# A change to a kernel

A Trainium2 kernel in Tile for eight cores. Each change is traced through the code before it is run; then its result is given, and at the end why.

## The inputs

From the reference program:

~~~python
D_MODEL = 1024
BATCH = 1
SEQ = 512
DEPTH = 2
GRID_W = 64
CTX_LEN = 256
HG_WIDTH = D_MODEL // 2
HG_HEADS = HG_WIDTH // 128
HG_DK = HG_WIDTH // HG_HEADS
HG_DV = HG_DK
ML_WIDTH = D_MODEL - HG_WIDTH
ML_HEADS = 4
ML_DK = ML_WIDTH // ML_HEADS // 2
ML_DV = ML_WIDTH // ML_HEADS
ML_CONV = 3
MIX_WIDTH = HG_WIDTH + ML_WIDTH
PROJ_DIM = 5 * HG_WIDTH + 2 * ML_HEADS * ML_DK + 2 * ML_WIDTH + 4 * ML_HEADS
CHUNK = 64
D_FF = 2816
N_EXPERTS = 8
TOP_K = 2
D_EXPERT = D_FF // TOP_K
DEEPNORM_ALPHA = (2 * DEPTH) ** 0.25
DEEPNORM_BETA = (8 * DEPTH) ** -0.25
LN_EPS = 1e-5
RMS_EPS = 1e-6
kernel_name = "hgrn2_mlstm_hybrid_dit_moe"
_drawn_inputs = setup_float32
def setup_float32(seed: int = 0) -> dict:
    key = jax.random.key(0)
    ks = jax.random.split(key, 24)
    nrm = jax.random.normal
    f32 = jnp.float32
    n_dense = (DEPTH + 1) // 2
    n_moe = DEPTH // 2
    d_in = D_MODEL ** -0.5
    ig_b = 0.1 * nrm(ks[10], (DEPTH, 2, 1, ML_HEADS), f32)
    fg_b = jnp.linspace(3.0, 6.0, ML_HEADS, dtype=f32) + 0.1 * nrm(ks[11], (DEPTH, 2, 1, ML_HEADS), f32)
    return {
        "x": nrm(ks[0], (BATCH, SEQ, D_MODEL), f32),
        "c": nrm(ks[1], (BATCH, D_MODEL), f32),
        "ctx": nrm(ks[2], (BATCH, CTX_LEN, D_MODEL), f32),
        "c_ctx": nrm(ks[3], (D_MODEL,), f32),
        "w_ada": 0.5 * d_in * nrm(ks[4], (DEPTH, D_MODEL, 6 * D_MODEL), f32),
        "b_ada": 0.02 * nrm(ks[5], (DEPTH, 6 * D_MODEL), f32),
        "w_in": d_in * nrm(ks[6], (DEPTH, D_MODEL, PROJ_DIM), f32),
        "ml_conv_w": (ML_CONV ** -0.5) * nrm(ks[7], (DEPTH, ML_CONV, 2 * ML_HEADS * ML_DK), f32),
        "ml_conv_b": 0.02 * nrm(ks[8], (DEPTH, 2 * ML_HEADS * ML_DK), f32),
        "hg_lower_bound": 0.1 * nrm(ks[9], (DEPTH, 2, HG_WIDTH), f32),
        "ml_gate_bias": jnp.concatenate([ig_b, fg_b], axis=2),
        "hg_norm": 1.0 + 0.05 * nrm(ks[12], (DEPTH, HG_HEADS, HG_DV), f32),
        "ml_norm": 1.0 + 0.05 * nrm(ks[13], (DEPTH, ML_HEADS, ML_DV), f32),
        "w_out": DEEPNORM_BETA * (MIX_WIDTH ** -0.5) * nrm(ks[14], (DEPTH, MIX_WIDTH, D_MODEL), f32),
        "ln_g": 1.0 + 0.05 * nrm(ks[15], (DEPTH, 2, D_MODEL), f32),
        "ln_b": 0.02 * nrm(ks[16], (DEPTH, 2, D_MODEL), f32),
        "ffn_w_gate_up": d_in * nrm(ks[17], (n_dense, D_MODEL, 2 * D_FF), f32),
        "ffn_w_down": DEEPNORM_BETA * (D_FF ** -0.5) * nrm(ks[18], (n_dense, D_FF, D_MODEL), f32),
        "router_w": d_in * nrm(ks[19], (n_moe, D_MODEL, N_EXPERTS), f32),
        "router_b": 0.01 * nrm(ks[20], (n_moe, N_EXPERTS), f32),
        "moe_w_gate_up": d_in * nrm(ks[21], (n_moe, N_EXPERTS, D_MODEL, 2 * D_EXPERT), f32),
        "moe_w_down": DEEPNORM_BETA * (D_EXPERT ** -0.5) * nrm(ks[22], (n_moe, N_EXPERTS, D_EXPERT, D_MODEL), f32),
    }
def setup_float32(seed=0):
    import zlib
    import numpy as np
    out = dict(_drawn_inputs(seed))
    spreads = {}
    factors = {'ctx': 6.237,
     'c_ctx': 4.363,
     'b_ada': 4.366,
     'ml_conv_b': 8.0,
     'hg_lower_bound': 23.779,
     'hg_norm': 8.0,
     'ml_norm': 8.0,
     'router_b': 47.431}
    for name, (base, spread) in spreads.items():
        noise = np.random.default_rng([zlib.crc32(name.encode()), seed]).standard_normal(out[name].shape)
        drawn = base * np.exp(spread * noise) if base else spread * noise
        out[name] = __import__('jax').numpy.asarray(drawn.astype(out[name].dtype))
    for name, factor in factors.items():
        out[name] = (out[name] * factor).astype(out[name].dtype)
    return out
def setup_inputs():
    return {k: jnp.asarray(v).astype(jnp.bfloat16) for k, v in setup_float32(0).items()}
~~~

## The kernel

This version passes the check below. Parts that the changes do not touch are left out, as marked.

~~~python
import contextlib
import ml_dtypes
import numpy as np
import concourse.bass as bass
import concourse.tile as tile
from concourse import mybir
F32 = mybir.dt.float32
BF = mybir.dt.bfloat16
U8 = mybir.dt.uint8
ALU = mybir.AluOpType
AF = mybir.ActivationFunctionType
RG = [list(range(8))]
ALPHA = 4.0 ** 0.25
LN_EPS = 1e-5
RMS_EPS = 1e-6
T = 768
LN32 = float(np.log(32.0))
MASKED = (1, 2, 4, 8)
SCAN = (
# ... lines 20 to 45 stand in the diff
    mybir.EngineType.PE,
    mybir.EngineType.Activation,
    mybir.EngineType.DVE,
    mybir.EngineType.Pool,
    mybir.EngineType.SP,
}
DIRECT = (16, 32, 64)
def input_shard_spec():
    return {
        "w_ada": (None, None, ("core_a", "core_b", "hbm")),
        "b_ada": (None, ("core_a", "core_b", "hbm")),
        "hg_lower_bound": (None, "hbm", ("core_a", "core_b")),
        "ml_gate_bias": (None, "hbm", None, ("core_a", "core_b")),
        "moe_w_gate_up": (None, ("core_a", "core_b", "hbm"), None, None),
        "moe_w_down": (None, ("core_a", "core_b", "hbm"), None, None),
    }
def _consts(nc):
    eye = np.eye(128, dtype=np.float32)
    own = np.zeros((128, 128), np.float32)
    part = 0
    for nts in ((0, 1), (2, 3, 4, 5)):
        for ab in range(2):
            for nt in nts:
                for q in range(8):
                    own[part, 16 * nt + 8 * ab + (7 - q if ab else q)] = 1.0
                    part += 1
    gath = np.zeros((2, 128, 128), np.float32)
    for r in range(8):
        for ab in range(2):
            for q in range(8):
                n = 127 - 8 * r - q if ab else 8 * r + q
                gath[0, 16 * r + 8 * ab + q, n] = 1.0
                gath[1, 16 * r + 8 * ab + q, 127 - n] = 1.0
    perm = np.stack([np.stack([eye, gath[0]], 1), np.stack([eye[::-1], gath[1]], 1)]).astype(ml_dtypes.bfloat16)
    fixed = np.stack([eye, own], 1).astype(ml_dtypes.bfloat16)
    i = np.arange(128)
    masks = [np.eye(128, dtype=np.uint8)]
    for h in MASKED + DIRECT:
        same = (i[:, None] // (2 * h)) == (i[None, :] // (2 * h))
        jf = (i[:, None] % (2 * h)) < h
        isec = (i[None, :] % (2 * h)) >= h
        masks.append((same & jf & isec).astype(np.uint8))
    masks = masks[:5] + [masks[5] | masks[6] | masks[7]]
    masks = np.stack(masks, 1)
    upper = (i[:, None] <= i[None, :]).astype(np.float32)
    neg = np.where(i[:, None] <= i[None, :], 0.0, -1e30).astype(np.float32)
    sel = np.zeros((8, 128, 8), np.float32)
    for p in range(8):
        sel[p, :, p] = 1.0
    qs = np.ones((128, 1), np.float32)
    qs[:64] = 0.125
    f32c = np.concatenate([eye, upper, neg, qs], 1)
    dsel = np.zeros((2, 128, 2), np.float32)
    dsel[0, :, 0] = 1.0
# ... lines 100 to 108 left out
def kernel(tc, ins, outs):
# ... lines 110 to 119 left out
    with es:
        P1 = es.enter_context(tc.tile_pool(name="consts", bufs=1))
# ... lines 122 to 129 left out
        V, S, G, TE, SP = nc.vector, nc.scalar, nc.gpsimd, nc.tensor, nc.sync
# ... lines 131 to 141 left out
        def vcopy(o, i):
            V.tensor_copy(o, i)
        def scopy(o, i):
# ... lines 145 to 149 left out
        S.dma_start(out=vrA[0:8, :], in_=ins["c"][0].rearrange("(k p) -> k p", p=128))
        fx = P1.tile([128, 2, 128], BF, name="fx")
        SP.dma_start(out=fx[:], in_=c_fixed[:, :, :])
        S.dma_start(out=vrA[16:28, :], in_=ins["b_ada"][:, :].rearrange("l (k p) -> (l k) p", p=128))
# ... lines 154 to 161 left out
        S.dma_start(out=pm4[:], in_=c_perm[bass.ds(d, 1), :, :, :].rearrange("o p x f -> (o p) x f"))
        perms, idb, ownp = (pm4[:, 0, :], pm4[:, 1, :]), fx[:, 0, :], fx[:, 1, :]
        vrB = P1.tile([90, 128], BF, name="vrB")
        G.dma_start(out=vrB[0:32, :], in_=ins["ln_g"][:, :, :].rearrange("l i (k p) -> (l i k) p", p=128))
        G.dma_start(out=vrB[32:64, :], in_=ins["ln_b"][:, :, :].rearrange("l i (k p) -> (l i k) p", p=128))
        G.dma_start(out=vrB[64:72, :], in_=ins["hg_norm"][:, :, :].rearrange("l h p -> (l h) p"))
        G.dma_start(out=vrB[72:80, :], in_=ins["ml_norm"][:, :, :].rearrange("l h p -> (l h) p"))
        G.dma_start(out=vrB[80:82, :], in_=ins["hg_lower_bound"][:, 0, :])
        cw = ins["ml_conv_w"][:, :, :].rearrange("l t (s c) -> (l t) s c", s=2)
        cb = ins["ml_conv_b"][:, :].rearrange("l (s c) -> l s c", s=2)
        G.dma_start(out=vrB[82:88, :].rearrange("r (s c) -> r s c", s=2), in_=cw[:, :, bass.ds(64 * h, 64)])
        G.dma_start(out=vrB[88:90, :].rearrange("r (s c) -> r s c", s=2), in_=cb[:, :, bass.ds(64 * h, 64)])
        ds2 = P1.tile([128, 2], F32, name="ds2")
        G.dma_start(out=ds2[:], in_=c_dsel[bass.ds(d, 1), :, :].rearrange("o p f -> (o p) f"))
# ... lines 176 to 179 left out
        def load_a(l, after=None):
# ... lines 181 to 186 left out
        def load_b(l, wA, wV, after=None):
# ... lines 188 to 201 left out
        def load_g(l, after=None):
# ... lines 203 to 217 left out
        def load_ffn(c, after=None):
# ... lines 219 to 232 left out
        def warm(func, src):
            dm = A.tile([1, 1], F32, name="dm", tag="dm", bufs=4)
            S.activation(dm[:], src, func, bias=epsc[0:1, 0:1], scale=0.0)
# ... lines 236 to 241 left out
        S.activation(sg[:], pva[:, 0:16], AF.Tanh, scale=0.5)
        V.tensor_scalar(sg[:], sg[:], 0.5, 0.5, ALU.mult, ALU.add)
# ... lines 244 to 252 left out
        def mods_send(l):
# ... lines 254 to 259 left out
            V.tensor_tensor(
# ... lines 261 to 263 left out
                ALU.add,
# ... lines 265 to 275 left out
            (recv,) = cc.sems
            inc = cc.remote_dma_broadcast_einops(malls[0][:], mrow0[:], remote_sem=recv, repeat="R p f -> S p R f")
            lwa = load_a(0, mrow0[0:1, 0:1])
            cc.wait_inc(recv, inc, acquire=[malls[0][:]])
        cf = P1.tile([128, 385], F32, name="cf")
        G.dma_start(out=cf[:], in_=c_f32[:, :])
        idf, upper, negm = cf[:, 0:128], cf[:, 128:256], cf[:, 256:384]
        mk = P1.tile([128, 6, 128], U8, name="mk")
        G.dma_start(out=mk[:], in_=c_mask[:, :, :])
        load_b(0, *lwa, malls[0][0:1, 0, 0:1])
        xo = A.tile([96, 1024], BF, name="xo", tag="xo")
        row = 0
        for name, nt in (("ctx", 2), ("x", 4)):
            for off in (8 * pid, (7 - pid) * 8 + 64):
                G.dma_start(
                    out=xo[row : row + 8 * nt, :],
                    in_=ins[name][0].rearrange("(t r) f -> t r f", t=nt)[:, bass.ds(off, 8), :],
                )
                row += 8 * nt
        wG = load_g(0)
        selt = P1.tile([128, 8], F32, name="selt")
        rb = P1.tile([128, 8], BF, name="rb")
        rw = P1.tile([128, 8, 8], BF, name="rw")
        wada.append(chunk("wada1"))
        SP.dma_start(
            out=wada[1][:].rearrange("p (k n) -> p k n", k=8), in_=ins["w_ada"][1].rearrange("(k p) n -> p k n", p=128)
        )
        SP.dma_start(out=selt[:], in_=c_sel[bass.ds(pid, 1), :, :].rearrange("o e f -> (o e) f"))
        SP.dma_start(out=rb[:], in_=ins["router_b"][0].partition_broadcast(128))
        SP.dma_start(out=rw[:], in_=ins["router_w"][0].rearrange("(k p) e -> p k e", p=128))
        wO = load_o(0)
        ffn = [load_ffn(c) for c in range(3)]
        def mcol(l, c, m, k):
            return modc[l][:, c, 8 * m + k : 8 * m + k + 1]
        def mbc(l, c, m, k0, k1, n):
            return modc[l][:, c, 8 * m + k0 : 8 * m + k1].unsqueeze(2).to_broadcast([128, k1 - k0, n])
        hT = A.tile([128, 8, T], BF, name="hT", tag="hT")
        mods_recv(0)
        gbf = P1.tile([128, 2, 2], F32, name="gbf")
        vc = P1.tile([128, 90], F32, name="vc")
        rwf = P1.tile([128, 8, 8], F32, name="rwf")
        upb = P1.tile([128, 128], BF, name="upb")
        oml1 = P1.tile([128, 1], F32, name="oml1")
        kfc = P1.tile([128, 2, 4], F32, name="kfc")
        for x, v in enumerate((-0.25, 0.25, 0.5, 0.5)):
            V.memset(kfc[:, 0, x : x + 1], v)
        hnorm = P1.tile([128, 16], F32, name="hnorm")
        tapc = P1.tile([128, 2, 3], F32, name="tapc")
        tapt = P1.tile([128, 2, 3], F32, name="tapt")
        def column_consts():
            pvc = lv("pvc")
            mm(pvc[:, 0:90], vrB[:], idb[0:90, 0:90], True, True)
            V.tensor_copy(vc[:], pvc[:, 0:90])
# ... lines 329 to 340 stand in the diff
            G.tensor_copy(rwf[:], rw[:])
            G.tensor_copy(upb[:], upper)
            S.activation(oml1[:], oml1[:], AF.Tanh, scale=0.5)
            G.tensor_scalar(oml1[:], oml1[:], 0.5, 0.5, ALU.mult, ALU.add)
            for x, (m_, a_) in enumerate(((-0.25, 0.0), (0.25, 0.0), (0.5, 0.0), (-0.5, 1.0))):
                G.tensor_scalar(kfc[:, 1, x : x + 1], oml1[:], m_, a_, ALU.mult, ALU.add)
            G.tensor_scalar_mul(hnorm[:], vc[:, 64:80], 0.5)
        xrt = A.tile([128, 8, 96], F32, name="xres", tag="xres", bufs=2)
        ho0 = A.tile([128, 8, 96], BF, name="ho", tag="ho")
        xres, ho = xrt[:], ho0[:]
        def own_tokens():
            for half in range(2):
                pxo = ps("pxo")
                for k in range(4):
                    mm(pxo[:, 96 * k : 96 * k + 96], xo[:, 512 * half + 128 * k : 512 * half + 128 * k + 128], ownp[0:96, 0:96], True, True)
# ... lines 356 to 365 stand in the diff
            G.tensor_tensor(ho0[:, :, a:b], tv, mbc(0, c, 0, 0, 8, b - a), ALU.add)
        def lncol(l, i):
            o = (l * 2 + i) * 8
            return vc[:, o : o + 8], vc[:, 32 + o : 40 + o]
        gpr = {}
        def fold(l, i, l2, m_shift, m_scale):
            g, b = lncol(l, i)
            t = P1.tile([128, 2, 2, 8], F32, name=f"gpr{l}{i}")
            G.tensor_tensor(
                t[:, :, 0, :], modc[l2][:, :, 8 * m_scale : 8 * m_scale + 8], g.unsqueeze(1).to_broadcast([128, 2, 8]), ALU.mult
            )
            G.tensor_tensor(
                t[:, :, 1, :], modc[l2][:, :, 8 * m_scale : 8 * m_scale + 8], b.unsqueeze(1).to_broadcast([128, 2, 8]), ALU.mult
            )
            G.tensor_tensor(t[:, :, 1, :], t[:, :, 1, :], modc[l2][:, :, 8 * m_shift : 8 * m_shift + 8], ALU.add)
            gpr[l, i] = t
        def layer_norm(xr, pv, l, m, i, nctx, ntok):
            u = A.tile([128, 8, 96], F32, name="u", tag="t3a")
            ub = A.tile([128, 8, 96], BF, name="ub", tag="mqk")
            us = A.tile([128, 8, 96], BF, name="us", tag="mkT")
            pst = ps("pst")
            for half in range(2):
                k0, k1 = 4 * half, 4 * half + 4
                if nctx:
                    V.tensor_tensor(u[:, k0:k1, 0:nctx], pv[half][:, :, 0:nctx], mbc(l, 1, m, k0, k1, nctx), ALU.mult)
                V.tensor_tensor(
                    u[:, k0:k1, nctx:ntok], pv[half][:, :, nctx:ntok], mbc(l, 0, m, k0, k1, ntok - nctx), ALU.mult
                )
                uv = u[:, k0:k1, 0:ntok]
                V.scalar_tensor_tensor(uv, xr[:, k0:k1, 0:ntok], ALPHA, uv, ALU.mult, ALU.add)
                G.tensor_copy(ub[:, k0:k1, 0:ntok], uv)
                S.activation(us[:, k0:k1, 0:ntok], uv, AF.Square)
            for half in range(2):
                for c, src in ((0, ub), (1, us)):
                    for k in range(4 * half, 4 * half + 4):
                        mm(
                            pst[:, 128 * c : 128 * c + ntok],
                            onesb[:],
                            src[:, k, 0:ntok],
                            c == 0 and k == 0,
                            k == 7,
                            skip_group_check=True,
                        )
            if i == 0:
                busy(8, 512)
            st3 = A.tile([128, 3, 96], F32, name="st3", tag="st3")
            mu, rs, t0 = (st3[:, x, 0:ntok] for x in range(3))
            V.tensor_scalar_mul(mu, pst[:, 0:ntok], 1.0 / 1024)
            V.tensor_tensor(t0, mu, mu, ALU.mult)
            V.scalar_tensor_tensor(t0, pst[:, 128 : 128 + ntok], 1.0 / 1024, t0, ALU.mult, ALU.subtract)
            S.activation(t0, t0, AF.Sqrt, bias=epsc[:, 0:1])
            if (l, i) != (1, 1):
                warm(AF.Tanh, t0[0:1, 0:1])
# ... lines 419 to 434 left out
        def modulated(nt, l, i, nctx, ntok, dt, tag):
# ... lines 436 to 439 left out
            if nctx:
                tmc = A.tile([128, 8, 32], F32, name="tmc", tag="ktok")
                G.tensor_tensor(tmc[:], nt[:, :, 0:nctx], cols(1, 0, 0, 8, nctx), ALU.mult)
                G.tensor_tensor(hm[:, :, 0:nctx], tmc[:], cols(1, 1, 0, 8, nctx), ALU.add)
# ... lines 444 to 446 left out
            V.tensor_tensor(hm[:, 0:5, nctx:ntok], tmp[:], cols(0, 1, 0, 5, nx), ALU.add)
            for k in range(5, 8):
                S.activation(
                    hm[:, k, nctx:ntok],
                    nt[:, k, nctx:ntok],
                    AF.Identity,
                    bias=t[:, 0, 1, k : k + 1],
                    scale=t[:, 0, 0, k : k + 1],
                )
            return hm
        def affine(nt, l, i, ntok):
# ... lines 458 to 461 left out
            G.tensor_tensor(xv, xv, b.unsqueeze(2).to_broadcast([128, 8, ntok]), ALU.add)
            return x2
        xg = None
        for l in range(2):
# ... lines 466 to 472 left out
            GM = ((0, 3), (3, 6)) if l == 0 else ((2, 4), (4, 6))
# ... lines 474 to 487 left out
            def settle(k, part):
# ... lines 489 to 491 left out
                if l:
                    (vcopy if on_v else scopy)(o, i)
                elif on_v:
                    V.tensor_scalar(o, i, mcol(0, 1 - part, 1, k), mcol(0, 1 - part, 0, k), ALU.mult, ALU.add)
                else:
                    S.activation(o, i, AF.Identity, bias=mcol(0, 1 - part, 0, k), scale=mcol(0, 1 - part, 1, k))
# ... lines 498 to 529 left out
            ab, lf, cs, Bc, ac, nac, fl, ngi = (g6[:, x, :] for x in range(8))
# ... lines 531 to 540 left out
            sts = [A.tile([128, 128], F32, name=f"st{x}", tag=f"st{x}") for x in range(2)]
            sv = snd[:].rearrange("p s (y t a q) -> p s y t a q", y=2, t=nto, a=2)
            c0 = 128 * lt0
            def clear():
# ... lines 545 to 548 left out
            def ship(p, y, ga, gb_, engs):
                pv4 = p[:, 0 : 128 * (gb_ - ga)].rearrange("p (t s q) -> p s t q", s=16, q=8)
                o = sv[:, :, y, ga - lt0 : gb_ - lt0]
                engs[0](o[:, :, :, 0, :], pv4[:, 0:8])
                engs[1](o[:, :, :, 1, :], pv4[:, ::-1, :, ::-1][:, 0:8])
            def proj(j, i, part=None):
# ... lines 555 to 560 left out
            def proj_both(j):
# ... lines 562 to 569 left out
            def feat_f():
                for i in range(2):
                    a, b = seg(i)
                    S.activation(sgq[:, a:b], sh["p", 0, i][:, 0 : b - a], AF.Tanh, scale=0.5)
                for i in range(2):
                    a, b = seg(i)
                    V.tensor_scalar(Kf[:, a:b], sgq[:, a:b], kfc[:, l, 0:1], kfc[:, l, 1:2], ALU.mult, ALU.add)
                    S.activation(KB[0][:, a:b], Kf[:, a:b], AF.Copy)
                    V.tensor_scalar(f1[:, a:b], sgq[:, a:b], kfc[:, l, 2:3], kfc[:, l, 3:4], ALU.mult, ALU.add)
            def feat_q():
                sqs = []
                for i in range(2):
                    sq = A.tile([128, 384], F32, name="sq", tag="sq", bufs=2)
                    S.activation(sq[:], sh["p", 1, i][:, 0:384], AF.Tanh, scale=0.5)
                    sqs.append(sq)
                for i in range(2):
                    a, b = seg(i)
                    V.scalar_tensor_tensor(Qf[:, a:b], sqs[i][:], 1.0, sh["p", 1, i][:, 0:384], ALU.add, ALU.mult)
                    S.activation(QB[0][:, a:b], Qf[:, a:b], AF.Copy)
            def fprod():
# ... lines 590 to 599 left out
            def qupd(x):
                if x == 1:
                    V.tensor_tensor(Qf[:, c0:T], Qf[:, c0:T], f1[:, c0:T], ALU.mult)
# ... lines 603 to 606 left out
                s0 = c0 // (2 * hh)
                qv = halves(Qf, hh, 1, c0)
                V.tensor_tensor(qv, qv, fv[:, s0:, 0].unsqueeze(2).to_broadcast([128, nb - s0, hh]), ALU.mult)
            def qcst(x):
                qb = QB[x % 2]
                if x == 1:
                    S.activation(qb[:, c0:T], Qf[:, c0:T], AF.Copy)
                else:
                    hh = 1 << (x - 1)
                    S.activation(halves(qb, hh, 1, c0), halves(Qf, hh, 1, c0), AF.Copy)
            def kbuf(x):
                return KB[max(x - 1, 0) % 3]
            def kstep(x):
# ... lines 620 to 622 left out
                kv = halves(Kf, hh, 0, 0)
                G.tensor_tensor(kv, kv, fv[:, :, 1].unsqueeze(2).to_broadcast([128, nb, hh]), ALU.mult)
# ... lines 625 to 627 left out
                else:
                    hh = 1 << (x - 1)
                    G.tensor_copy(halves(kb, hh, 0, c0), halves(Kf, hh, 0, c0))
            def qcast():
                G.tensor_copy(QB[0][:, c0:T], Qf[:, c0:T])
            def idle():
                busy(6, 512)
            def first_mm(g):
# ... lines 636 to 644 left out
            def levelmm(x):
# ... lines 646 to 665 left out
            def merge(x):
# ... lines 667 to 673 left out
            def gates_mm():
# ... lines 675 to 679 left out
            def chain(x):
                gi, gf = gz[:, :, 0], gz[:, :, 1]
                if x == 0:
                    V.tensor_tensor(
# ... lines 684 to 686 left out
                        ALU.add,
                    )
                    S.activation(ab, gf, AF.Abs)
                    S.activation(ab, ab, AF.Exp, scale=-1.0)
# ... lines 691 to 705 left out
                elif x == 4:
                    V.tensor_copy(Bc, sh["pb"][:, 0:6])
                    V.scalar_tensor_tensor(ac, gz[:, :, 0], -LN32, Bc, ALU.add, ALU.subtract)
                else:
                    V.tensor_sub(fl, sh["pmm"][:, 0:6], Bc)
                    S.activation(fl, fl, AF.Exp)
                    for (ga, gb_), p in zip(GM, sh["pmb"]):
                        n = gb_ - ga
                        S.activation(mneg[:, 128 * ga : 128 * gb_], p[:, 0 : 128 * n], AF.Copy)
            def logsig(x):
                y, u, e, t = nac, ac, fl, Bc
                if x == 0:
                    V.tensor_scalar(y, ab, -0.30685, 1.0, ALU.mult, ALU.add)
# ... lines 719 to 721 left out
                else:
                    V.tensor_tensor(t, e, u, ALU.mult)
                    V.scalar_tensor_tensor(y, t, -1.0, y, ALU.add, ALU.add)
                if x < 2:
                    S.activation(e, y, AF.Exp, scale=-1.0)
                    return
                V.scalar_tensor_tensor(lf, gz[:, :, 1], 0.0, y, ALU.min, ALU.subtract)
                V.memset(cs[:, 0:1], 0.0)
                V.tensor_tensor_scan(cs[:, 1:6], onesf[:, 0:5], lf[:, 0:5], 0.0, ALU.mult, ALU.add)
            def chain_mm(x):
                if x == 0:
# ... lines 733 to 736 left out
                    mm(par, cs, onesf[:], False, True)
                elif x == 5:
                    sh["pb"] = ps("pb")
                    mm(sh["pb"][:, 0:6], upper, lf, True, False)
                    mm(sh["pb"][:, 0:6], onesf[:], cs, False, True)
# ... lines 742 to 744 left out
                else:
# ... lines 746 to 749 left out
                    for ga, gb_ in GM:
# ... lines 751 to 761 left out
            def maskrow(x):
                ga, gb_ = GM[x]
                n = gb_ - ga
                G.tensor_tensor(
# ... lines 766 to 768 left out
                    ALU.add,
                )
            def conv(i):
                a, b = seg(i)
                S.activation(zb[:, a:b], sh["p", 2, i][:, 0 : b - a], AF.Copy)
            def conv_mm(i):
# ... lines 775 to 782 left out
                    mm(zv[:, :, 1:wdt], dg[:, 0, :], iv[:, :, 0 : wdt - 1], False, False, skip_group_check=True)
                    mm(zv[:, :, 0 : wdt - 1], dg[:, 2, :], iv[:, :, 1:wdt], False, True, skip_group_check=True)
            def conv_silu(i):
                a, b = seg(i)
                S.activation(zs[:, a:b], sh["z", i][:, 0 : b - a], AF.Tanh, scale=0.5)
                V.scalar_tensor_tensor(mqk[:, a:b], zs[:, a:b], 1.0, sh["z", i][:, 0 : b - a], ALU.add, ALU.mult)
            def kshift(i):
                a, b = seg(i)
                p = ps("pmk")
                mm(p[0:64, 0:384], idb[:, 64:128], mqk[:, a:b], True, True)
                sh["mk", i] = p
            def kshift_copy(i):
                a, b = seg(i)
                S.activation(mkT[:, a:b], sh["mk", i][0:64, 0:384], AF.Copy)
            def vals(lt):
                pv = sh["pv", lt] = ps("pv")
                for k in range(8):
                    mm(pv[:, 0:256], hT[:, k, 128 * lt : 128 * lt + 128], wV[:, k, 0:256], k == 0, k == 7)
            def vals_copy(lt):
                S.activation(vt[:, lt, 0:256], sh["pv", lt][:, 0:256], AF.Copy)
            def kt(x):
                ga, gb_ = ((0, 3), (3, 5))[x]
                if x == 0:
                    sh["ktok"] = A.tile([128, 640], BF, name="ktok", tag="ktok")
                ktok, p = sh["ktok"], lv("pkt")
                for lt in range(ga, gb_):
                    mm(p[:, 128 * (lt - ga) : 128 * (lt - ga) + 128], kbuf(8)[:, 128 * lt : 128 * lt + 128], idb, True, True)
                (vcopy if x else scopy)(ktok[:, 128 * ga : 128 * gb_], p[:, 0 : 128 * (gb_ - ga)])
            def kv(x):
                ga, gb_ = ((0, 3), (3, 5))[x]
                p = ps("pds")
                for lt in range(ga, gb_):
                    o = 128 * (lt - ga)
                    mm(p[:, o : o + 128], sh["ktok"][:, 128 * lt : 128 * lt + 128], vt[:, lt, 0:128], True, True)
                    sh["ds", lt] = p[:, o : o + 128]
            def stt(lt):
                st = sts[lt % 2]
                if lt == 0:
                    V.tensor_copy(st[:], sh["ds", 0])
                else:
                    V.scalar_tensor_tensor(
                        st[:], sts[1 - lt % 2][:], sh["ft"][7][:, lt : lt + 1], sh["ds", lt], ALU.mult, ALU.add
                    )
                G.tensor_copy(stb[:, lt, :], st[:])
            def hg_in(x):
                ga, gb_ = GM[x]
                po = sh["poh", x] = lv("poh")
                for lt in range(ga, gb_):
                    o = 128 * (lt - ga)
                    mm(po[:, o : o + 128], vt[:, lt, 0:128], at[:, lt, :], lt == ga, lt == 0, skip_group_check=True)
            def hg_state(x):
                ga, gb_ = GM[x]
                po = sh["poh", x]
                for lt in range(max(ga, 1), gb_):
# ... lines 837 to 843 stand in the diff
                wdt = T - i0
                if j < 2:
                    et = sh["et", j] = A.tile([128, T], F32, name="et", tag="et", bufs=2)
                elif j == 3:
                    et = sh["et", j] = A.tile([128, 512], F32, name="et3", tag="t3a")
                else:
                    et = sh["et", j] = (sgq, None, zs[:, 0:384], zs[:, 384:768])[j - 2]
                bias = ac[:, j : j + 1]
                if j >= lt0:
                    S.activation(et[:, 0:128], mdt[:, 128 * j : 128 * j + 128], AF.Exp, bias=bias)
                    if wdt > 128:
                        S.activation(et[:, 128:wdt], mneg[:, i0 + 128 : T], AF.Exp, bias=bias)
                else:
                    S.activation(et[:, 0:wdt], mneg[:, i0:T], AF.Exp, bias=bias)
            def att_s(j):
                i0 = max(j, lt0) * 128
                wdt = T - i0
                off = sum(m.shape[-1] for m, _ in mat)
                mt = matall[:, off : off + wdt]
                for a in range(0, wdt, 512):
                    b = min(wdt, a + 512)
                    psj = ps("psj")
                    mm(psj[:, 0 : b - a], mkT[:, 128 * j : 128 * j + 128], mqk[0:64, i0 + a : i0 + b], True, True)
                    V.tensor_tensor(mt[:, a:b], psj[:, 0 : b - a], sh["et", j][:, a:b], ALU.mult)
                mat.append((mt, i0))
            def att_o(x):
                ga, gb_ = GM[x]
                n = gb_ - ga
                po = sh["po", x] = ps("po")
                pov = po[:, 0 : 129 * n].rearrange("p (i v) -> p i v", i=n)
                for i in range(ga, gb_):
                    for j in range(i + 1):
                        mt, i0 = mat[j]
                        o = 128 * i - i0
                        mm(pov[:, i - ga, :], mt[:, o : o + 128], vt[:, j, 128:257], j == 0, j == i)
            def att_n(x):
                ga, gb_ = GM[x]
                n = gb_ - ga
                pov = sh["po", x][:, 0 : 129 * n].rearrange("p (i v) -> p i v", i=n)
                dn = A.tile([128, 2, 3], F32, name="dn", tag="dn", bufs=2)
                V.scalar_tensor_tensor(dn[:, 0, 0:n], pov[:, :, 128], -1.0, fl[:, ga:gb_], ALU.mult, ALU.max)
                V.tensor_tensor(dn[:, 0, 0:n], dn[:, 0, 0:n], pov[:, :, 128], ALU.max)
                V.reciprocal(dn[:, 1, 0:n], dn[:, 0, 0:n])
                V.tensor_tensor(
                    otok[:, ga:gb_, :], pov[:, :, 0:128], dn[:, 1, 0:n].unsqueeze(2).to_broadcast([128, n, 128]), ALU.mult
                )
                pt = sh["pt", x] = ps("pt")
# ... lines 891 to 897 stand in the diff
                pgv = sh["pg", y][:, 0:384].rearrange("p (m t) -> p m t", m=4)[:, :, 0:ntok]
                for m in (2 * part, 2 * part + 1):
                    for k in range(8):
                        mm(pgv[:, m, :], wG[:, k, y, 128 * m : 128 * m + 128], ho[:, k, 0:ntok], k == 0, k == 7)
            def og_act(y):
                pgv = sh["pg", y][:, 0:384].rearrange("p (m t) -> p m t", m=4)[:, :, 0:ntok]
                gv = gt[:, 4 * y : 4 * y + 4, 0:ntok]
                nb_ = hnorm[:, 8 * y + 4 * l : 8 * y + 4 * l + 4].unsqueeze(2).to_broadcast([128, 4, ntok])
                S.activation(gv, pgv, AF.Tanh, scale=0.5)
                if y == 0:
                    V.scalar_tensor_tensor(gv, gv, 1.0, pgv, ALU.add, ALU.mult)
                    G.tensor_tensor(gv, gv, nb_, ALU.mult)
                else:
                    V.scalar_tensor_tensor(gv, gv, 1.0, nb_, ALU.add, ALU.mult)
            def mods1():
                if l == 0:
                    sh["mrow1"] = mods_send(1)
            def own():
                if l == 0:
                    own_tokens()
            def own2(c):
                if l == 0:
                    own_mod(c)
            def consts():
                if l == 0:
                    column_consts()
# ... lines 924 to 929 stand in the diff
                if l == 0:
# ... lines 931 to 937 stand in the diff
            def run(steps):
                for step in steps.split():
                    name, *args = step.split(":")
                    ops[name](*(int(x) for x in args))
            run(SCAN[l])
            rcv = A.tile([128, 8, 2 * ntok], BF, name="rcv", tag="et", bufs=2)
# ... lines 944 to 950 stand in the diff
                ffn += [load_ffn(c, g1) for c in range(3, 6)]
                ffn += [load_ffn(c) for c in range(6, 11)]
            else:
                load_moe(3, g1)
                load_moe(4)
                load_moe(5)
            warm(AF.Sqrt, gt[0:1, 7, 0:1])
            y32 = A.tile([128, 8, 96], F32, name="y32", tag="t3c")
            rv = rcv[:].rearrange("p (h d) (y t a q) -> p h d y t a q", d=2, y=2, t=nto, a=2)
            yv = y32[:, :, 0:ntok].rearrange("p (y h) (t a q) -> p y h t a q", y=2, a=2, q=8)
            for y in range(2):
                for a in range(2):
                    eng = V
                    for s, e in ((0, 2), (2, 6)) if l == 0 else ((0, 4),):
                        eng.tensor_tensor(
                            yv[:, y, :, s:e, a, :], rv[:, :, 0, y, s:e, a, :], rv[:, :, 1, y, s:e, 1 - a, :][:, :, ::-1, :], ALU.add
                        )
            ysq = A.tile([128, 8, 96], BF, name="ysq", tag="otok")
            prc = ps("prc")
            for y in range(2):
                m0, m1 = 4 * y, 4 * y + 4
                S.activation(ysq[:, m0:m1, 0:ntok], y32[:, m0:m1, 0:ntok], AF.Square)
                for m in range(m0, m1):
                    mm(prc[0:ntok, m : m + 1], ysq[:, m, 0:ntok], onesb[:, 0:1], True, True)
            yg = A.tile([128, 8, 96], F32, name="yg", tag="t3b")
            for y in range(2):
                m0, m1 = 4 * y, 4 * y + 4
                V.tensor_tensor(yg[:, m0:m1, 0:ntok], y32[:, m0:m1, 0:ntok], gt[:, m0:m1, 0:ntok], ALU.mult)
            busy(2, 512)
            rsc = A.tile([96, 8], F32, name="rsc", tag="rsc")
            rsh = A.tile([96, 2, 8], BF, name="rsh", tag="rsh")
            S.activation(rsc[0:ntok, :], prc[0:ntok, 0:8], AF.Sqrt, bias=epsc[0:ntok, 1:2], scale=1.0 / 128)
            V.reciprocal(rsc[0:ntok, :], rsc[0:ntok, :])
            V.tensor_copy(rsh[0:ntok, 0, :], rsc[0:ntok, :])
            V.tensor_tensor(rsh[0:ntok, 1, :], rsc[0:ntok, :], rsh[0:ntok, 0, :], ALU.subtract)
            yb = A.tile([128, 8, 96], BF, name="yb", tag="at")
            for y in range(2):
                m0, m1 = 4 * y, 4 * y + 4
                pr = ps("pr")
                prv = pr[:, 0:384].rearrange("p (m t) -> p m t", m=4)[:, :, 0:ntok]
                for m in range(4):
                    for x in range(2):
                        mm(
                            prv[:, m, :],
                            rsh[0:ntok, x, m0 + m : m0 + m + 1].to_broadcast([ntok, 128]),
                            idb[0:ntok, 0:ntok],
                            x == 0,
                            x == 1,
                        )
                V.tensor_tensor(yb[:, m0:m1, 0:ntok], yg[:, m0:m1, 0:ntok], prv, ALU.mult)
            pxs = [ps("px") for _ in range(2)]
            pxv = [p[:, 0:384].rearrange("p (m t) -> p m t", m=4) for p in pxs]
            for mh in range(2):
                for kh in range(2):
                    for m in range(4 * mh, 4 * mh + 4):
                        for k in range(4 * kh, 4 * kh + 4):
                            mm(
                                pxv[m // 4][:, m % 4, 0:ntok],
                                wO[kh][:, k - 4 * kh, 128 * m : 128 * m + 128],
                                yb[:, k, 0:ntok],
                                k == 0 and m % 4 == 0,
                                k == 7,
# ... lines 1013 to 1018 stand in the diff
                pfv = [p[:, 0:384].rearrange("p (m t) -> p m t", m=4) for p in pfo]
                acts = {}
                def up(c):
                    gu, _ = ffn[c]
                    pgu = lv("pgu")
                    pguv = pgu[:, 0:384].rearrange("p (g m t) -> p g m t", g=2, m=2)
                    for g in range(2):
                        for m in range(2):
                            for k in range(8):
                                mm(pguv[:, g, m, :], gu[:, k, g, 128 * m : 128 * m + 128], h2[:, k, :], k == 0, k == 7)
                    sl = A.tile([128, 2, 96], F32, name="sl", tag="sl", bufs=2)
                    S.activation(sl[:], pguv[:, 0], AF.Tanh, scale=0.5)
                    ac2 = A.tile([128, 2, 96], BF, name="ac2", tag="ac2", bufs=2)
                    V.scalar_tensor_tensor(sl[:], sl[:], 1.0, pguv[:, 0], ALU.add, ALU.mult)
                    V.scalar_tensor_tensor(ac2[:], sl[:], 0.5, pguv[:, 1], ALU.mult, ALU.mult)
                    acts[c] = ac2
                def down(c):
                    _, wd = ffn[c]
                    for m in range(8):
                        for k in range(2):
                            mm(
                                pfv[m // 4][:, m % 4, :],
                                wd[:, k, 128 * m : 128 * m + 128],
                                acts[c][:, k, :],
                                c == 0 and k == 0 and m % 4 == 0,
                                c == 10 and k == 1,
                                skip_group_check=True,
                            )
                up(0)
                x1 = affine(nt, 0, 0, ntok)
                lwa = load_a(1, x1[0:1, 0, 0:1])
                load_b(1, *lwa)
                for c in range(1, 11):
                    up(c)
                    down(c - 1)
                    if c == 1:
                        mown1 = sh["mrow1"]
                        with tc.collective(replica_groups=RG, shared_outs=[malls[1][:]], sems=1) as cc:
                            (recv,) = cc.sems
                            inc = cc.remote_dma_broadcast_einops(
                                malls[1][:], mown1[:], remote_sem=recv, repeat="R p f -> S p R f"
                            )
                            cc.wait_inc(recv, inc, acquire=[malls[1][:]])
                    if c == 8:
                        mods_recv(1)
                        fold(0, 1, 1, 0, 1)
                        fold(1, 0, 1, 3, 4)
                warm(AF.Sqrt, acts[10][0:1, 0, 0:1])
                down(10)
                xg = [
                    A.tile([128, 6, 512], BF, name="xg0", tag="xt"),
                    FW.tile([128, 6, 512], BF, name="xg1", tag="ch"),
                ]
                xsend = A.tile([96, 1024], BF, name="xsend", tag="xo")
                with tc.collective(replica_groups=RG, shared_outs=[x_[:] for x_ in xg], sems=2) as cc:
# ... lines 1074 to 1076 left out
                    for half in range(2):
# ... lines 1078 to 1081 left out
                        (vcopy if half else scopy)(xsend[:, fs], ptk[0:96, :])
# ... lines 1083 to 1114 left out
            else:
# ... lines 1116 to 1123 left out
                for half in range(2):
# ... lines 1125 to 1127 left out
                    if half == 0:
                        scopy(hsend[:, 0:512], ptk[0:64, :])
                busy(10, 512)
                lg = A.tile([64, 8], F32, name="lg", tag="lg")
                V.tensor_tensor(lg[:], plg[0:64, 0:8], rb[0:64, :], ALU.add)
# ... lines 1133 to 1137 left out
                vcopy(hsend[:, 512:1024], ptk[0:64, :])
# ... lines 1139 to 1141 left out
                S.activation(cb_[:], lg[:], AF.Tanh, scale=1.0, bias=nsum[:])
                V.tensor_scalar(cb_[:], cb_[:], 0.5, 0.5, ALU.mult, ALU.add)
# ... lines 1144 to 1146 left out
                hs = big[:, 4096:6144].rearrange("p (k n) -> p k n", k=8)
# ... lines 1148 to 1162 left out
                V.tensor_reduce(wtk, cg[:], mybir.AxisListType.X, ALU.add)
# ... lines 1164 to 1181 left out
                def moe_block(s0, ns):
# ... lines 1183 to 1189 left out
                    for kk in range(4):
# ... lines 1191 to 1195 left out
                        (scopy if kk % 2 else vcopy)(
                            hs[:, 2 * kk : 2 * kk + 2, 0:ns], pg[:, 0 : 2 * ns].rearrange("p (k n) -> p k n", k=2)
                        )
                    pds_ = {}
                    def eup(m):
                        gu, _ = moe[m // 2]
                        c0 = 128 * (m % 2)
                        pg = lv("pgm")
                        for g in range(2):
                            for k in range(8):
                                mm(pg[:, ns * g : ns * g + ns], gu[:, k, g, c0 : c0 + 128], hs[:, k, 0:ns], k == 0, k == 7)
                        sl = A.tile([128, 256], F32, name="slm", tag="sq", bufs=2)
                        S.activation(sl[:, 0:ns], pg[:, 0:ns], AF.Tanh, scale=0.5)
                        V.scalar_tensor_tensor(sl[:, 0:ns], sl[:, 0:ns], 1.0, pg[:, 0:ns], ALU.add, ALU.mult)
                        V.scalar_tensor_tensor(actm[:, m, 0:ns], sl[:, 0:ns], 0.5, pg[:, ns : 2 * ns], ALU.mult, ALU.mult)
                    def edown(m):
                        _, wd = moe[m // 2]
                        for st in range(nst):
                            for f in range(2):
                                if m == 0:
                                    pds_[st, f] = ps("pdn")
                                mm(
                                    pds_[st, f][:],
                                    actm[:, m, 128 * st : 128 * st + 128],
# ... lines 1220 to 1226 left out
                    for st in range(nst):
                        for t in range(4):
                            for x in range(2):
                                mm(
                                    pw[:, st : st + 1],
                                    oh[:, t, 128 * st : 128 * st + 128],
# ... lines 1233 to 1238 left out
                    for st in range(nst):
                        pt = ps("pot")
                        for t in range(4):
                            mm(pt[:, 128 * t : 128 * t + 128], oh[:, t, 128 * st : 128 * st + 128], idb, True, True)
                        scopy(oht[:, st, :], pt[:])
# ... lines 1244 to 1247 left out
                    for st in range(nst):
                        S.activation(ysl[:, st, 0:512], pds_[st, 0][:], AF.Copy, scale=wsl[:, st : st + 1])
                        V.tensor_scalar_mul(ysl[:, st, 512:1024], pds_[st, 1][:], wsl[:, st : st + 1])
                    for f in range(8):
                        pd = lv("pso")
                        for st in range(nst):
                            mm(pd[:], ysl[:, st, 128 * f : 128 * f + 128], oht[:, st, :], st == 0, st == nst - 1)
                        pdv = pd[:].rearrange("p (t r q) -> p r t q", t=4, r=8)
                        mv = moh[f // 4][:, :, f % 4, :].rearrange("p r (t q) -> p r t q", t=4)
                        if s0 == 0:
                            (scopy if f % 2 else vcopy)(mv, pdv)
                        else:
                            V.tensor_tensor(mv, mv, pdv, ALU.add)
# ... lines 1261 to 1297 left out
                with tc.collective(replica_groups=RG, shared_outs=[xf[:]], sems=2) as cc:
                    incs = []
                    for half in range(2):
# ... lines 1301 to 1304 left out
                        for a in range(2):
                            nva = ntv[:, k0:k1, a, :, ::-1] if a else ntv[:, k0:k1, a]
                            V.tensor_tensor(
# ... lines 1308 to 1310 left out
                                ALU.add,
# ... lines 1312 to 1315 left out
                        (vcopy if half else scopy)(xsend[:, fs], ptk[0:64, :])
# ... lines 1317 to 1335 left out
~~~

## The check

Each version is built for the chip and then run in the instruction-level simulator with its race detector on. The run must end, and the outputs must be finite and agree with the reference within bounds. A version can fail by a data race, a semaphore race, a deadlock, NaN or inf, wrong values, a read of memory that it has not written, or a refusal by the build. The simulator fills memory that was never written with NaN and refuses most reads of bytes that still belong to an earlier tile. Tile gives a tile its slot at its first write; tiles of one tag take their slots in the order in which the code first writes them, while other ready work may be reordered; a deadlock over slots is found when the kernel is built.

## Change 1, to the kernel above

~~~diff
--- before.py
+++ after.py
@@ -20,26 +20,26 @@
     """
 ms K K2 f F pp:1 O z q c:0 qu:1 qk:1 ku:2 proj:2:0 w:0 l0:0 l0:1 qu:2 mg:0 ku:3
 proj:2:1:0 qk:2 w:1 cv:0
-lm:1 proj:2:1:1 qu:3 w:2 mg:1 ku:4
-lm:2 p:0 qk:3 qu:4 mg:2 cm:0 v:0 cv:1 ku:5 O2:0
-lm:3 p:5 c:1 qk:4 qu:5 mg:3 v:1 cs:0 vc:0 cm:1 ku:6 O2:1
-lm:4 p:1 qk:5 qu:6 c:4 mg:4 v:2 vc:1 cs:1 ku:7
-lm:5 c:2 qk:6 qu:7 v:3 p:2 vc:2 k:0 ku:8
-lm:6 c:3 qk:7 qu:8 k:1 v:4 vc:3 kc:0 mr:0 kc:1
-lm:7 mr:1 e:0 s:0 v:5 vc:4 e:1 kt:0 kt:1 s:1 mg:5
-vc:5 kv:0 kv:1 qc e:2 s:2 st:0 st:1 e:3 hi:0 hi:1 st:2 s:3 e:4 st:3 s:4 o:0 e:5 st:4 s:5 hs:0 hs:1 n:0 o:1 hx:0 x:0 hx:1 n:1 x:1
+lm:1 proj:2:1:1 qu:3 w:2 mg:1 D ku:4
+lm:2 p:0 qk:3 qu:4 mg:2 cm:0 v:0 cv:1 ku:5
+lm:3 p:5 c:1 qk:4 qu:5 v:1 p:1 mg:3 cs:0 vc:0 cm:1 ku:6
+lm:4 c:2 qk:5 qu:6 c:4 v:2 p:2 vc:1 mg:4 ku:7
+lm:5 c:3 qk:6 qu:7 v:3 vc:2 cs:1 k:0 mr:0 ku:8
+lm:6 qk:7 qu:8 k:1 kc:0 v:4 vc:3 mr:1 kc:1 e:0
+lm:7 s:0 v:5 vc:4 e:1 mg:5 kt:0 kt:1 s:1
+vc:5 kv:0 kv:1 qc O2:0 O2:1 e:2 s:2 st:0 st:1 e:3 hi:0 hi:1 st:2 s:3 g:0:0 e:4 st:3 s:4 o:0 e:5 st:4 s:5 g:0:1 hs:0 hs:1 g:1:0 o:1 n:0 hx:0 hx:1 g:1:1 n:1 x:0 x:1
 """,
     """
-ms K2 f F pp:1 z q c:0 qu:1 qk:1 ku:2 proj:2:0 w:0 l0:0 l0:1 qu:2 mg:0 ku:3
+ms D f F pp:1 z q c:0 qu:1 qk:1 ku:2 proj:2:0 w:0 l0:0 l0:1 qu:2 mg:0 ku:3
 proj:2:1:0 qk:2 w:1 cv:0
-lm:1 proj:2:1:1 qu:3 w:2 mg:1 ku:4
+lm:1 proj:2:1:1 qu:3 w:2 mg:1  ku:4
 lm:2 p:0 qk:3 qu:4 mg:2 cm:0 v:0 cv:1 ku:5
-lm:3 p:5 c:1 qk:4 qu:5 mg:3 v:1 cs:0 vc:0 cm:1 ku:6
-lm:4 p:1 qk:5 qu:6 c:4 mg:4 v:2 vc:1 cs:1 ku:7
-lm:5 c:2 qk:6 qu:7 v:3 p:2 vc:2 k:0 ku:8
-lm:6 c:3 qk:7 qu:8 k:1 v:4 vc:3 kc:0 mr:0 kc:1
-lm:7 mr:1 e:0 s:0 v:5 vc:4 e:1 kt:0 kt:1 s:1 mg:5
-vc:5 kv:0 kv:1 qc e:2 s:2 st:0 st:1 e:3 hi:0 hi:1 st:2 s:3 e:4 st:3 s:4 o:0 e:5 st:4 s:5 hs:0 hs:1 n:0 o:1 hx:0 x:0 hx:1 n:1 x:1
+lm:3 p:5 c:1 qk:4 qu:5 v:1 p:1 mg:3 cs:0 vc:0 cm:1 ku:6
+lm:4 c:2 qk:5 qu:6 c:4 v:2 p:2 vc:1 mg:4 ku:7
+lm:5 c:3 qk:6 qu:7 v:3 vc:2 cs:1 k:0 mr:0 ku:8
+lm:6 qk:7 qu:8 k:1 kc:0 v:4 vc:3 mr:1 kc:1 e:0
+lm:7 s:0 v:5 vc:4 e:1 mg:5 kt:0 kt:1 s:1
+vc:5 kv:0 kv:1 qc  e:2 s:2 st:0 st:1 e:3 hi:0 hi:1 st:2 s:3 g:0:0 e:4 st:3 s:4 o:0 e:5 st:4 s:5 g:0:1 hs:0 hs:1 g:1:0 o:1 n:0 hx:0 hx:1 g:1:1 n:1 x:0 x:1
 """,
 )
 ORDERED = {
@@ -329,12 +329,9 @@
             V.tensor_copy(gbf[:], gb[:])
             V.tensor_sub(oml1[:], vc[:, 80:81], vc[:, 81:82])
         def tap_consts():
-            for l in range(2):
-                c0, c2 = vc[:, 82 + 3 * l : 83 + 3 * l], vc[:, 84 + 3 * l : 85 + 3 * l]
-                for o, x, y in ((0, c0, c2), (2, c2, c0)):
-                    G.tensor_scalar_mul(tapc[:, l, o : o + 1], x, ds2[:, 0:1])
-                    G.tensor_scalar(tapt[:, l, o : o + 1], y, ds2[:, 1:2], tapc[:, l, o : o + 1], ALU.mult, ALU.add)
-                G.tensor_copy(tapt[:, l, 1:2], vc[:, 83 + 3 * l : 84 + 3 * l])
+            tv = vc[:, 82:88].rearrange("p (l t) -> p l t", l=2)
+            V.tensor_scalar_mul(tapc[:], tv, ds2[:, 0:1])
+            V.scalar_tensor_tensor(tapt[:], tv[:, :, ::-1], ds2[:, 1:2], tapc[:], ALU.mult, ALU.add)
             G.tensor_sub(su6[:], upper[0:6, 0:6], idf[0:6, 0:6])
         su6 = P1.tile([6, 6], F32, name="su6")
         def late_consts():
@@ -356,10 +353,6 @@
                 V.tensor_copy(xrt[:, 4 * half : 4 * half + 4, :], pxo[:, 0:384].rearrange("p (k t) -> p k t", k=4))
         def own_mod(c):
             a, b = ((32, 96), (0, 32))[c]
-            if c == 0:
-                for k in range(8):
-                    S.activation(ho0[:, k, a:b], xrt[:, k, a:b], AF.Identity, bias=mcol(0, 0, 0, k), scale=mcol(0, 0, 1, k))
-                return
             tm = A.tile([128, 8, 64], F32, name="tm", tag="t3c")
             tv = tm[:, :, 0 : b - a]
             G.tensor_tensor(tv, xrt[:, :, a:b], mbc(0, c, 1, 0, 8, b - a), ALU.mult)
@@ -837,7 +830,7 @@
                     o = 128 * (lt - ga)
                     mm(po[:, o : o + 128], stb[:, lt - 1, :], QB[0][:, 128 * lt : 128 * lt + 128], False, True, skip_group_check=True)
             def hg_ship(x):
-                ship(sh["poh", x], 0, *GM[x], (scopy, vcopy))
+                ship(sh["poh", x], 0, *GM[x], (scopy, scopy))
             mat = []
             def att_e(j):
                 i0 = max(j, lt0) * 128
@@ -891,7 +884,7 @@
                 for i in range(ga, gb_):
                     mm(pt[:, 128 * (i - ga) : 128 * (i - ga) + 128], otok[:, i, :], idb, True, True)
             def att_ship(x):
-                ship(sh["pt", x], 1, *GM[x], (scopy, vcopy))
+                ship(sh["pt", x], 1, *GM[x], (scopy, vcopy if x else scopy))
             def og(y, part):
                 if part == 0:
                     sh["pg", y] = ps("pg")
@@ -924,6 +917,7 @@
             def taps():
                 if l == 0:
                     tap_consts()
+            def diags():
                 for x in range(3):
                     G.tensor_scalar_mul(dg[:, x, :], idb, tapt[:, l, x : x + 1])
             def consts2():
@@ -931,7 +925,7 @@
                     late_consts()
                     fold(0, 0, 0, 3, 4)
             ops = dict(
-                proj=proj, f=feat_f, q=feat_q, F=fprod, qu=qupd, qk=qcst, ku=kstep, lm=levelmm, mg=merge, z=gates_mm, ms=clear, c=chain, p=chain_mm, K=consts, K2=taps, K3=consts2, l0=first_mm, qc=qcast, Z=idle, O2=own2, w=logsig, pp=proj_both, mr=maskrow, cv=conv, cm=conv_mm, cs=conv_silu,
+                proj=proj, f=feat_f, q=feat_q, F=fprod, qu=qupd, qk=qcst, ku=kstep, lm=levelmm, mg=merge, z=gates_mm, ms=clear, c=chain, p=chain_mm, K=consts, K2=taps, D=diags, K3=consts2, l0=first_mm, qc=qcast, Z=idle, O2=own2, w=logsig, pp=proj_both, mr=maskrow, cv=conv, cm=conv_mm, cs=conv_silu,
                 k=kshift, kc=kshift_copy, v=vals, vc=vals_copy, kt=kt, kv=kv, st=stt, hi=hg_in, hs=hg_state, hx=hg_ship,
                 e=att_e, s=att_s, o=att_o, n=att_n, x=att_ship, g=og, ga=og_act, M=mods1, O=own,
             )
@@ -944,7 +938,7 @@
             with tc.collective(replica_groups=RG, shared_outs=[rcv[:]], sems=1) as cc:
                 (recv,) = cc.sems
                 inc = cc.remote_dma_broadcast_einops(rcv[:], snd[:], remote_sem=recv, rearrange="R p S f -> S p R f")
-                run("K3 g:0:0 g:0:1 ga:0 g:1:0 g:1:1 ga:1 M")
+                run("K3 ga:0 ga:1")
                 cc.wait_inc(recv, inc, acquire=[rcv[:]])
             g1 = rcv[0:1, 0, 0:1]
             if l == 0:
@@ -1013,6 +1007,7 @@
                                 skip_group_check=True,
                             )
             nt = layer_norm(xres, pxv, l, 2, 0, nctx, ntok)
+            run("M")
             if l == 0:
                 h2 = modulated(nt, 0, 0, nctx, ntok, BF, "ho")
                 pfo = [ps("pfo") for _ in range(2)]
~~~

### Trace

1. The hunks, in order.
   - SCAN, layer 0: `D` is added after `mg:1`. `p:1`, `c:2`, `p:2`, `c:3` come earlier and `cs:1` later, as do `O2:0` and `O2:1`. `e:0` and `mr` move up. The four `g` steps enter the last row, and `n:0` falls behind `o:1`.
   - SCAN, layer 1: `K2` becomes `D`, with the same reordering.
   - `tap_consts`: two V instructions on `tapc` and `tapt` [128,2,3].
   - `own_mod`: the c == 0 branch on S goes, so both c use `tm` (tag t3c) on G.
   - `hg_ship`, `att_ship`: the second copy goes to S, for both x and for x == 0.
   - `taps` is split into `taps` and `diags`, and `ops` gains `D`.
   - The collective's run shrinks to `K3 ga:0 ga:1`.
   - `run("M")` follows `layer_norm`.

2. Does the vector form give the same taps? `tv` is vc[:, 82:88] as (l, t), so tv[l,0] is column 82+3l and tv[l,2] is 84+3l. The first instruction gives tapc = tv·ds0, the second tapt = reversed tv·ds1 + tapc. At t=0 this is c0·ds0 + c2·ds1; at t=2 it is c2·ds0 + c0·ds1. Both match the old loop. At t=1 it is c1·(ds0+ds1). The printed `dsel[0, :, 0] = 1.0` makes row 0 sum to one; row 1's setting falls in left-out lines, but old taps 0 and 2 needed the same one-hot pair. All of `tapc`, its new middle column included, is written before it is read.

3. Are the operands legal? Both are V instructions on F32 SBUF tensors with a [128,1] F32 scalar, all starting at partition 0, so the different-quadrant hang described in the Trainium skill's VectorE page does not arise. A reversed inner step already occurs on V in `ship`. `vc` is written in `K`, before `K2`. Legal.

4. Who writes `dg` before `conv_mm` reads it? In layer 0, `D` ends the lm:1 row and `cm:0` is in the lm:2 row, with `K2` earlier still. In layer 1, `D` is the second step and `tapt` for l=1 came from layer 0. The loop writes x = 0, 1, 2. Writer precedes reader in both layers. The allocation of `dg` is left out.

5. Does `ho0` get all its columns before `g:0:0`? `O2:0` takes (a,b) = (32,96), 64 wide, which is all of `tm`'s last dimension; `O2:1` takes (0,32). Together they cover 0..95. The arithmetic is xrt·mod1 + mod0, the same as the removed Identity activation. The row reads `qc O2:0 O2:1 ... s:3 g:0:0`, so G's writes precede the matmul reads and Tile tracks the dependency. `xrt` comes from `own`, earlier.

6. Can the t3c tiles block one another? Two `tm` tiles are now written. The second waits for the first, whose readers are earlier instructions on G. `y32` follows after the scan. A hidden t3c tile between lm:3 and the last row would matter, but none of the printed tiles there uses it: `et3` is t3a, `ktok` is ktok, `et` is et. No printed cycle.

7. Does the moved chain read anything too early? `c:1` then `p:1` keep their order, as do `p:1`, `c:2`, `p:2`, `c:3`. `c:4` reads `sh["pb"]` from `p:5`, now in the row before. The one swapped pair is `c:2` and `c:4`: `c:4` writes `Bc` and `ac`, and `c:2` is left out. `p:1` preceded `c:4` before too, so what it sends to `c:2` needs neither. Whether `c:2` itself reads `ac` is not printed. `p:2` and `c:3`, which uses `Bc` in `fl`, still follow `c:4`.

8. Are `e:0` and `s:0` fed? `mneg` is written in `c:3` (lm:5 row), and `mr:0` follows in that row. `mr:1` precedes `e:0` in lm:6. `s:0` reads mkT columns 0..127, from `kc:0` in lm:6, and mqk up to column 767, whose second half comes from `cs:1` in lm:5. `k:1`, reading mqk 384..767, is in lm:6. `e:4` reuses zs[:, 0:384] after the `cs` steps. Each writer comes first.

9. Can PSUM slots deadlock in lm:4 and lm:5? `cm:1` opens z1, held until `cs:1`. `v:2` opens pv2. `p:2` opens pmm and two pmb tiles. pv1 goes at `vc:1`, which does not depend on `p:2`; pb goes at `c:4`. If S kept program order, `c:3` would run while z1, pv2, pmm, pmb0, pmb1 are live: five. The `ps` count is left out. If `moe_block` has nst = 2, its four `pdn` tiles beside `pot` would also ask for about five, which suggests room, but the call order there is unseen. `vc:2` and `cs:1` depend on nothing from `p:2`, so a reordering schedule needs fewer.

10. And in the last row, where pg0 and pg1 stay open until `ga`? After `s:5` the psj tiles are consumed by V. At `o:1` pg0, pg1, po0 and po1 are live: four. `n:0` consumes po0 on V before writing pt0, so four again. `n:1` consumes po1 before pt1, leaving pg0, pg1, pt0, pt1: four. `poh` uses `lv` with two tiles, as before. `ga:0` and `ga:1` wait only on pg and constants. This is no worse than step 9.

11. Do the ship copies on S lose anything? pv4[:, ::-1, :, ::-1] has three free dimensions with negative steps; the Trainium skill puts operands in start-plus-step form and names no positive-only rule for ScalarE. ScalarE reads any dtype from PSUM, and the output goes to SBUF. Both copies of a tile are now on one engine, so they cannot collide in a bank with each other.

12. Does moving `M` close a cycle? `mods_send(1)` reads `wada[1]`. The loads `load_ffn(3..10)` now precede it in code, and one may wait for wada1's slot. They are not needed by `layer_norm`; `up(0)` uses ffn[0], loaded earlier. So PE reaches `M`, wada1 is released and the loads go on. The result `sh["mrow1"]` is read at c == 1, later. In layer 1 `mods1` does nothing. The left-out body would matter if it queued a DMA behind those loads; the printed part is a V add.

13. Weighing: values agree by steps 2 and 5, and every moved read has its writer ahead. What remains is slot order on left-out tags and the unseen `c:2`. The riskiest new access is the pg pair held through the attention tail; `V.tensor_tensor(otok[:, ga:gb_, :], pov...` releases each po before the next pt and so keeps the count at four. The forecast is that it passes, with a build deadlock over slots as the main alternative.

Verdict before the run: it passes the check (chance of passing: 77 in 100).

### Result

The version passed the check.

## Why change 1 passed

A near version read memory that it had not written, or went out of bounds:

~~~text
concourse.bass_interp.WorkerFailure: Worker process crashed during simulation: 1 (exit code 1), 2 (exit code 1), 3 (exit code 1), 4 (exit code 1), 5 (exit code 1), 6 (exit code 1), 7 (exit code 1), 8 (exit code 1)
Worker 1 raised RuntimeError: Attempt to read data for sbuf tensor ho_288 (id: 53) accessed memory that's uninitialized
(The other workers' errors are in this exception's `raised`, and on stderr.)
~~~

From that version to this one:

~~~diff
--- before.py
+++ after.py
@@ -28,5 +28,5 @@
 lm:6 qk:7 qu:8 k:1 kc:0 v:4 vc:3 mr:1 kc:1 e:0
 lm:7 s:0 v:5 vc:4 e:1 mg:5 kt:0 kt:1 s:1
-vc:5 kv:0 kv:1 qc e:2 s:2 st:0 st:1 g:0:0 e:3 hi:0 hi:1 st:2 s:3 g:0:1 e:4 st:3 s:4 o:0 e:5 st:4 s:5 hs:0 hs:1 O2:0 O2:1 g:1:0 o:1 n:0 hx:0 hx:1 g:1:1 n:1 x:0 x:1
+vc:5 kv:0 kv:1 qc O2:0 O2:1 e:2 s:2 st:0 st:1 e:3 hi:0 hi:1 st:2 s:3 g:0:0 e:4 st:3 s:4 o:0 e:5 st:4 s:5 g:0:1 hs:0 hs:1 g:1:0 o:1 n:0 hx:0 hx:1 g:1:1 n:1 x:0 x:1
 """,
     """
@@ -40,5 +40,5 @@
 lm:6 qk:7 qu:8 k:1 kc:0 v:4 vc:3 mr:1 kc:1 e:0
 lm:7 s:0 v:5 vc:4 e:1 mg:5 kt:0 kt:1 s:1
-vc:5 kv:0 kv:1 qc e:2 s:2 st:0 st:1 g:0:0 e:3 hi:0 hi:1 st:2 s:3 g:0:1 e:4 st:3 s:4 o:0 e:5 st:4 s:5 hs:0 hs:1  g:1:0 o:1 n:0 hx:0 hx:1 g:1:1 n:1 x:0 x:1
+vc:5 kv:0 kv:1 qc  e:2 s:2 st:0 st:1 e:3 hi:0 hi:1 st:2 s:3 g:0:0 e:4 st:3 s:4 o:0 e:5 st:4 s:5 g:0:1 hs:0 hs:1 g:1:0 o:1 n:0 hx:0 hx:1 g:1:1 n:1 x:0 x:1
 """,
 )
~~~

The easiest place to break is the gate matmul. `og` reads `ho[:, k, 0:ntok]`, and in layer 0 `ho` starts as `ho0`, whose only printed writes are in `own_mod`: `O2:0` fills columns 32..95 and `O2:1` fills 0..31. The change moves `O2` out of the early rows and brings `g` into the last row, so their order there decides the case.

The passing row reads `qc O2:0 O2:1 e:2 ... s:3 g:0:0`. Both halves are written in code before the first matmul reads them, and Tile then makes PE wait for the Pool writes.

The near version reads `g:0:0 ... g:0:1 ... O2:0 O2:1 g:1:0`, so two `g` steps read `ho` while no instruction has written it. Its message, a read of "sbuf tensor ho_288" that is "uninitialized", matches that. The message names no instruction, but `ho0` is the only printed tile with `name="ho"`, and `g:0:0` is the first printed step that reads it.

Tile tracks dependencies in the order in which the code issues them, so it adds no wait for a write that comes later. In layer 1 `own2` does nothing because of `if l == 0`, so that row's order of `g` is not the fault. The simulator's pass does not settle a run on the chip.

The trace in hindsight. Step 5 decided it: it found the full cover of `ho0` and the `O2` steps ahead of `g:0:0`.

False: step 4, "`D` ends the lm:1 row"; the row ends `mg:1 D ku:4`, so `D` is last but one, still ahead of `cm:0`. Step 11, "Both copies of a tile are now on one engine"; `att_ship` for x = 1 keeps `(scopy, vcopy)`, so ScalarE and VectorE both read that tile.

Step 10 counted PSUM only from `s:5` on. Step 9's room of five was a guess from an unprinted `nst`. Steps 6, 7 and 12 left hidden t3c tiles, `c:2` and the slot of `wada1` open. The pass settles those for this build. Step 13 called the pg pair the riskiest new access; the near run broke at the read of `ho` instead.

To carry over. When a step string is reordered, check for each moved reader that every step whose writes it needs, here both `O2` halves of `ho0`, stands earlier in the same layer's string or in an earlier layer's.
